# A change to a kernel

A Trainium2 kernel in raw Bass. Each change is traced through the code before it is run; then its result is given, and at the end why.

## The inputs

From the reference program:

~~~python
D_MODEL = 1024
BATCH = 1
SEQ = 512
DEPTH = 2
DEC_BATCH = 8
DEC_SEQ = 4
PAST_LEN = 256
PAGE_SIZE = 128
PLE_DIM = 256
GLA_HEADS = 4
GLA_DK = 64
GLA_DV = 128
GLA_RANK = 16
GLA_GATE_NORM = 16.0
MLSTM_HEADS = 4
MLSTM_DQK = 64
MLSTM_DV = 128
MLSTM_FGATE_BIAS = 3.0
DIFF_HEADS = 4
DIFF_DQK = 64
DIFF_DV = 2 * DIFF_DQK
ROT_DIM = DIFF_DQK // 4
ROPE_THETA = 500000.0
Q_BLOCK = 128
CHUNK = 64
D_FF = -(-8 * D_MODEL // (3 * 256)) * 256
EPS = 1e-6
N_BRANCH = 3
GLA_VW = GLA_HEADS * GLA_DV
MLSTM_VW = MLSTM_HEADS * MLSTM_DV
DIFF_VW = DIFF_HEADS * DIFF_DV
MIX_V = GLA_VW + MLSTM_VW + DIFF_VW
IN_SPLITS = (GLA_HEADS * GLA_DK, GLA_HEADS * GLA_DK, GLA_VW, GLA_VW, GLA_RANK,
             MLSTM_HEADS * MLSTM_DQK, MLSTM_HEADS * MLSTM_DQK, MLSTM_VW, MLSTM_VW, 2 * MLSTM_HEADS,
             2 * DIFF_HEADS * DIFF_DQK, 2 * DIFF_HEADS * DIFF_DQK, DIFF_VW)
D_IN = sum(IN_SPLITS)
kernel_name = 'hybrid_gla_mlstm_diffattn_decode_step'
~~~

The reference program's inputs, by name, type and shape:

~~~text
x_prompt: float32 [1, 512, 1024]
x_sample: float32 [8, 4, 1024]
cache_k: float32 [2, 20, 128, 8, 64]
cache_v: float32 [2, 20, 128, 4, 128]
state_gla: float32 [2, 8, 4, 64, 128]
state_mlstm_c: float32 [2, 8, 4, 64, 128]
state_mlstm_n: float32 [2, 8, 4, 64]
state_mlstm_m: float32 [2, 8, 4]
page_table: int32 [8, 2]
p_prompt: float32 [2, 1, 512, 256]
p_sample: float32 [2, 8, 4, 256]
g_mix: float32 [2, 1024]
w_in: float32 [2, 1024, 4632]
w_gla_gk: float32 [2, 16, 256]
b_gla_gk: float32 [2, 256]
g_gla_norm: float32 [2, 128]
b_mlstm_if: float32 [2, 8]
g_mlstm_norm: float32 [2, 128]
diff_lambda: float32 [2, 4, 64]
g_diff_norm: float32 [2, 128]
w_branch: float32 [2, 1536, 1024]
w_gate: float32 [2, 1024, 3072]
w_out: float32 [2, 1024, 1024]
g_ffn: float32 [2, 1024]
w_ffn_gate: float32 [2, 1024, 2816]
w_ffn_up: float32 [2, 1024, 2816]
w_ffn_down: float32 [2, 2816, 1024]
g_ple: float32 [2, 1024]
w_ple_gate: float32 [2, 1024, 1024]
w_ple_proj: float32 [2, 256, 1024]
g_final: float32 [1024]
~~~

## The kernel

This version passes the check below. Parts that the changes do not touch are left out, as marked.

~~~python
from contextlib import ExitStack
import concourse.bass as bass
from concourse import mybir
F32 = mybir.dt.float32
F32R = mybir.dt.float32r
I32 = mybir.dt.int32
ALU = mybir.AluOpType
ACT = mybir.ActivationFunctionType
AX = mybir.AxisListType
P = 128
D = 1024
KD = D // P
SEQ, DEC_BATCH, DEC_SEQ = 512, 8, 4
NS = DEC_BATCH * DEC_SEQ
T = SEQ + NS
# ... lines 16 to 19 left out
PAGE, PAGES = 128, 2
# ... lines 21 to 30 left out
COL_GLA, COL_LR, COL_ML, COL_IF, COL_DF = 0, 1536, 1552, 3088, 3096
RAW, SPLIT = 4, 2
# ... lines 33 to 41 left out
class Between:
    def __init__(self, piece, total):
        self.piece, self.total, self.n = piece, total, 0
    def __call__(self, count=1):
        for _ in range(min(count, self.total - self.n)):
            self.piece(self.n)
            self.n = self.n + 1
    def rest(self):
        self(self.total - self.n)
def halves(ap):
    return ap.rearrange("p (h n) -> p h n", h=2)
def program(nc, a, c, o):
    ctx = ExitStack()
    with ctx:
# ... lines 56 to 96 left out
        gains = fixed.put("gains", [P, 3, KD])
# ... lines 98 to 130 left out
        A = a_A.again().put("A", [P, 8, T])
        B = a_H.again().put("B", [P, 8, T])
# ... lines 133 to 187 left out
        u_g = t.put("u_g", [P, 2, T])
# ... lines 189 to 214 left out
        def signals(names):
            new = [ctx.enter_context(nc.semaphore(n)) for n in names.split()]
            sems.extend(new)
            return new
        s.const_in, s.io_in, s.io_turned, s.io_copied, s.io_out = signals(
            "const_in io_in io_turned io_copied io_out")
        s.par_in, s.greset_in, s.rreset_in, s.trig_in, s.gst_in, s.mst_in = signals(
            "par_in greset_in rreset_in trig_in gst_in mst_in")
        s.mn_in, s.ptok_in = signals(
            "mn_in ptok_in")
        s.w_in0, s.w_in1, s.w_in2, s.w_in3, s.wh_split, s.wl_split = signals(
            "w_in0 w_in1 w_in2 w_in3 wh_split wl_split")
# ... lines 227 to 246 left out
        s.ml_ab, s.ml_ln, s.ml_f, s.ml_rows, s.ml_ex, s.ml_col_ps = signals(
            "ml_ab ml_ln ml_f ml_rows ml_ex ml_col_ps")
        s.ml_col, s.ml_wi_ps, s.ml_wi, s.ml_kw, s.ml_d_ps, s.ml_d = signals(
            "ml_col ml_wi_ps ml_wi ml_kw ml_d_ps ml_d")
        s.ml_s_ps, s.ml_sd, s.ml_e_ps = signals(
            "ml_s_ps ml_sd ml_e_ps")
        s.ml_n_ps, s.ml_den_ps, s.ml_ad, s.ml_o, s.ml_c_ps, s.ml_c = signals(
            "ml_n_ps ml_den_ps ml_ad ml_o ml_c_ps ml_c")
        s.ml_qn, s.ml_kwm_ready = signals(
            "ml_qn ml_kwm_ready")
        s.rope_ps, s.rope_done, s.lam_sum, s.lam_exp, s.lam_ready = signals(
            "rope_ps rope_done lam_sum lam_exp lam_ready")
        s.sc_ps, s.nm_ready, s.e_ready, s.w_ready, s.wt_ps, s.wt_copied = signals(
            "sc_ps nm_ready e_ready w_ready wt_ps wt_copied")
        s.pv_ps, s.pv_copied = signals(
            "pv_ps pv_copied")
        s.page0, s.page1, s.vpage0, s.vpage1, s.vpage2, s.vpage3 = signals(
            "page0 page1 vpage0 vpage1 vpage2 vpage3")
        s.v_used, s.kt_copied, s.qbd_ready, s.ss_ps, s.ss_nm, s.ss_e = signals(
            "v_used kt_copied qbd_ready ss_ps ss_nm ss_e")
# ... lines 267 to 273 stand in the diff
            "p_ps p_copied ph_ready pl_ready")
        s.f_lin, s.f_silu, s.f_hid, s.fh_ready, s.fl_ready, s.e_lin = signals(
            "f_lin f_silu f_hid fh_ready fl_ready e_lin")
        [s.e_sig] = signals("e_sig")
        s.act_step, s.dve_step, s.y_ps, s.y_ready = signals(
            "act_step dve_step y_ps y_ready")
        s.w_in = [s.w_in0, s.w_in1, s.w_in2, s.w_in3]
# ... lines 281 to 318 left out
        CHUNK, OUT, cc, oo = {}, {}, 0, 0
# ... lines 320 to 325 left out
        def load_chunk(sp, n, view, src):
            if n >= RAW:
                sp.wait_ge(s.wl_split, n - (RAW - 1))
            sp.dma_start(view(raw[n % RAW]), src).then_inc(s.w_in[n % RAW], 16)
        def high_chunk(act, n, kb=KD):
            act.wait_ge(s.w_in[n % RAW], w_count(n, 0, 4))
            if n >= SPLIT:
                act.wait_ge(s.chunk_done, n - (SPLIT - 1))
            act.activation(wH[n % SPLIT][:, 0:kb, :], raw[n % RAW][:, 0:kb, :], ACT.Copy).then_inc(s.wh_split, 1)
        def low_chunk(pool, n, kb=KD):
            pool.wait_ge(s.wh_split, n + 1)
            pool.tensor_tensor(wL[n % SPLIT][:, 0:kb, :], raw[n % RAW][:, 0:kb, :], wH[n % SPLIT][:, 0:kb, :].bitcast(F32),
                               ALU.subtract).then_inc(s.wl_split, 1)
        def both_loop(pool, name, count=12, per=4):
            base = CHUNK[name]
            with pool.Fori(0, count // per) as i:
                for j in range(per):
                    n = base + j
                    pool.wait_ge(s.w_in[n % RAW], w_count(n, i, per))
                    pool.wait_ge(s.chunk_done, n + per * i - (SPLIT - 1))
                    pool.tensor_tensor(wH[n % SPLIT][:, :, :], raw[n % RAW][:, :, :],
                                       ones[:, 0:1].unsqueeze(1).to_broadcast([P, KD, P]), ALU.mult).then_inc(s.wh_split, 1)
                    pool.wait_ge(s.wh_split, n + 1 + per * i)
                    pool.tensor_tensor(wL[n % SPLIT][:, :, :], raw[n % RAW][:, :, :], wH[n % SPLIT][:, :, :].bitcast(F32),
                                       ALU.subtract).then_inc(s.wl_split, 1)
        def w_count(slot_chunk, i, per):
            slot = slot_chunk % RAW
            more = 48 if slot == CHUNK["small"] % RAW and slot_chunk >= CHUNK["small"] else 0
            return 16 * (slot_chunk // RAW + 1) + more + 16 * (per // RAW) * i
        def load_loop(sp, name, count, kb, source, per=4, first=0):
            base = CHUNK[name]
            def turn(i, start):
                for j in range(per):
                    n = base + j + per * i
                    if start + j >= RAW:
# ... lines 361 to 372 stand in the diff
                high_chunk(act, n)
            with act.Fori(1, count // per) as i:
                for j in range(per):
                    n = base + j
                    act.wait_ge(s.w_in[n % RAW], w_count(n, i, per))
                    act.wait_ge(s.chunk_done, n + per * i - (SPLIT - 1))
                    act.activation(wH[n % SPLIT][:, :, :], raw[n % RAW][:, :, :], ACT.Copy).then_inc(s.wh_split, 1)
        def low_loop(pool, name, count, kb, per=4):
            base = CHUNK[name]
            with pool.Fori(0, count // per) as i:
                for j in range(per):
                    n = base + j
                    pool.wait_ge(s.wh_split, n + 1 + per * i)
                    pool.tensor_tensor(wL[n % SPLIT][:, 0:kb(j), :], raw[n % RAW][:, 0:kb(j), :],
                                       wH[n % SPLIT][:, 0:kb(j), :].bitcast(F32), ALU.subtract).then_inc(s.wl_split, 1)
        def blocks_product(pe, n, slot, hi, lo, blocks, start, stop):
            for at, (wk, xk) in enumerate(blocks):
                for w, x in ((wH, hi), (wH, lo), (wL, hi)):
                    for half in range(2):
                        mm = pe.matmul(G[:, slot, half, 0:HALF], w[n % SPLIT][:, wk, :],
# ... lines 393 to 396 left out
        def panel_chunk(pe, n, out, hi, lo, i=0, per=0, before=None):
            pe.wait_ge(s.wl_split, n + 1 + per * i)
            if out >= 2 or per:
                pe.wait_ge(s.out_taken, out - 1 + per * i)
# ... lines 401 to 408 left out
        def panel_piece(pe, name, at):
            j, part = at // 4, at % 4
            n, out = CHUNK[name] + j, OUT[name] + j
            if part == 0:
                pe.wait_ge(s.wl_split, n + 1)
# ... lines 414 to 418 left out
        def panel_loop(pe, name, count, hi, lo, first=0, per=4):
            base, out = CHUNK[name], OUT[name]
# ... lines 421 to 425 left out
        def x_high(act, n, k, sq, gain, h_ready=None):
            if h_ready is not None:
                act.wait_ge(h_ready, k + 1)
            act.activation(xH[:, k, :], h[:, k, :], ACT.Copy, scale=gain[:, k:k + 1]).then_inc(s.xh_ready, 1)
# ... lines 430 to 437 left out
        def norm_factor(act, step, n):
            act.wait_ge(s.stat_ps, n + 1)
            step(act.activation(halves(rB[:, :]), M01, ACT.Ln, scale=1.0 / D, bias=epsc[:, 0:1]))
            act.activation(rB[:, :], rB[:, :], ACT.Exp, scale=-0.5).then_inc(s.r_ready, 1)
# ... lines 442 to 466 left out
        def branch_pe(pe, b, fill):
            for hd in range(HEADS):
                fill(1)
# ... lines 470 to 476 left out
        def branch_act(act, step, b, gate):
            if gate is not None:
                func, src = gate
# ... lines 480 to 482 left out
            for hd in range(HEADS):
                act.wait_ge(s.bn_ps, b * HEADS + hd + 1)
                act.activation(halves(rO[b][:, hd, :]), M01, ACT.Ln, scale=1.0 / DV,
                               bias=epsc[:, 0:1]).then_inc(s.bn_ln, 1)
            act.wait_ge(s.bn_ln, (b + 1) * HEADS)
# ... lines 488 to 494 stand in the diff
            if gate is not None:
                step(ins)
# ... lines 497 to 502 stand in the diff
        def take(dve, out, dst):
            dve.wait_ge(s.chunk_done, out + 1)
            dve.tensor_tensor(halves(dst), out2(out % 2), halves(rB[:, :]), ALU.mult).then_inc(s.out_taken, 1)
        def merge_chunks(b):
            n = CHUNK[f"merge{b}"]
            for q in range(KD // 2):
                yield n + 3 * q, "gate", 2 * q
                yield n + 3 * q + 1, "gate", 2 * q + 1
                yield n + 3 * q + 2, "branch", 2 * q
# ... lines 512 to 515 left out
        with nc.Fori(0, DEPTH) as layer:
            def at(x):
                return x[bass.ds(layer, 1)]
            with nc.Block() as block:
# ... lines 520 to 526 stand in the diff
                    for j in range(2):
                        sp.dma_start(bif[32 + 32 * j:32 + 32 * j + HEADS, :],
                                     at(a["b_mlstm_if"])[:, HEADS * j:HEADS * (j + 1)].rearrange("o p -> p o")).then_inc(s.par_in, 16)
                    sp.dma_start(wgk[:, :], at(a["w_gla_gk"]).rearrange("o r e -> (o r) e")).then_inc(s.par_in, 16)
                    sp.dma_start(lamv[:, :, :], at(a["diff_lambda"]).partition_broadcast(P).rearrange("p o r d -> p (o r) d")
# ... lines 532 to 539 stand in the diff
                    for at_col, col in ((0, COL_LR), (32, COL_IF), (64, COL_IF + HEADS), (96, COL_IF)):
                        sp.dma_start(raw[n % RAW][:, :, at_col:at_col + 32], win[:, :, col:col + 32]).then_inc(s.w_in[n % RAW], 16)
                    sp.dma_start(spill, h[:, :, :]).then_inc(s.spilled, 16)
# ... lines 543 to 546 left out
                    load_loop(sp, "ml", 12, lambda j: KD, lambda i, j: win[:, :, bass.ds(COL_ML + 4 * P * i + P * j, P)])
# ... lines 548 to 552 left out
                    load_df = Between(lambda j: load_chunk(sp, CHUNK["df"] + j, lambda r: r[:, :, :],
                                                           win[:, :, COL_DF + P * j:COL_DF + P * (j + 1)]), 12)
# ... lines 555 to 637 left out
                    load_loop(sp, "down", 4 * KD, lambda j: DOWN_K[j % 4][1],
                              lambda i, j: fd[:, DOWN_K[j % 4][0]:DOWN_K[j % 4][0] + DOWN_K[j % 4][1], bass.ds(2 * P * i + P * (j // 4), P)], per=8)
                    pg = at(a["w_ple_gate"]).rearrange("o (k p) e -> p (o k) e", p=P)
                    pp = at(a["w_ple_proj"]).rearrange("o (k p) e -> p (o k) e", p=P)
                    for q in range(2):
                        load_chunk(sp, CHUNK["ple"] + q, lambda r: r[:, :, :].rearrange("p (k o) n -> p k (o n)", k=KP),
                                   pp[:, :, 4 * P * q:4 * P * (q + 1)])
                    for m in range(KD):
                        load_chunk(sp, CHUNK["ple"] + 2 + m, lambda r: r[:, :, :], pg[:, :, P * m:P * (m + 1)])
# ... lines 647 to 649 left out
                    sp.wait_ge(s.kstore, 16 * 5)
                @block.gpsimd
# ... lines 652 to 660 stand in the diff
                    for n in range(10):
                        low_chunk(pool, CHUNK["ple"] + n)
                def gla_act(act, step):
                    to_tokens_act(act, TOK["gv"], lambda i, n: gv[0:n, i, :, :], HEADS * DV, HEADS)
                    for m in range(2):
# ... lines 666 to 670 left out
                        step(act.activation(g_az[:, :], g_az[:, :], ACT.Exp, scale=-1.0))
                        act.activation(g_az[:, :], g_az[:, :], ACT.Ln, bias=1.0).then_inc(s.gz_ln, 1)
                    act.wait_ge(s.g_b_ready, 2)
                    act.activation(g_E[:, :, :], g_b[:, :, :], ACT.Exp, scale=1.0 / 16).then_inc(s.g_e, 1)
                    act.wait_ge(s.g_qg, 1)
                    act.activation(g_E[:, :, :], g_b[:, :, :], ACT.Exp, scale=-1.0 / 16).then_inc(s.g_e, 1)
                    act.wait_ge(s.g_kg, 2)
                    act.activation(g_E[:, :, :], g_b[:, :, :], ACT.Exp, scale=1.0 / 16).then_inc(s.g_e, 1)
# ... lines 679 to 690 left out
                def gla_dve(dve, step):
                    def ml_out(n):
                        if n == 0:
                            dve.wait_ge(s.spilled, 16)
                        take(dve, OUT["ml"] + n, B[:, n, :] if n < 4 else mvf[:, n - 4, :] if n < 8 else B[:, n - 4, :])
                    taken = Between(ml_out, 12)
# ... lines 697 to 706 left out
                    for m in range(2):
# ... lines 708 to 715 left out
                        dve.tensor_tensor_scan(g_b[:, m, :], g_reset[:, :], g_E[:, m, :], 0.0, ALU.mult,
                                               ALU.add).then_inc(s.g_b_ready, 1)
# ... lines 718 to 730 left out
                    dve.tensor_tensor(g_kg[:, :, :], A[:, 2:4, :], g_E[:, :, :], ALU.mult).then_inc(s.g_kg, 1)
# ... lines 732 to 740 left out
                    dve.tensor_tensor(A[:, 2:4, :], A[:, 2:4, :], g_E[:, :, :], ALU.mult).then_inc(s.g_kd, 1)
# ... lines 742 to 754 left out
                    for n in range(NCH):
# ... lines 756 to 765 left out
                        step(dve.scalar_tensor_tensor(out=g_S[:, n, 0, :], in0=g_S[:, n - 1, 0, :], scalar=g_dec[:, 0, n:n + 1],
                                                      in1=ps[:, 0, :], op0=ALU.mult, op1=ALU.add))
                        dve.scalar_tensor_tensor(out=g_S[:, n, 1, :], in0=g_S[:, n - 1, 1, :], scalar=g_dec[:, 1, n:n + 1],
                                                 in1=ps[:, 1, :], op0=ALU.mult, op1=ALU.add).then_inc(s.g_s, 1)
# ... lines 770 to 774 left out
                    for b in range(DEC_BATCH):
# ... lines 776 to 778 left out
                        step(dve.scalar_tensor_tensor(out=g_Sin[:, b, 0, :], in0=g_Sin[:, b, 0, :], scalar=g_dec[:, 0, n:n + 1],
                                                      in1=ps[:, 0, :], op0=ALU.mult, op1=ALU.add))
                        dve.scalar_tensor_tensor(out=g_Sin[:, b, 1, :], in0=g_Sin[:, b, 1, :], scalar=g_dec[:, 1, n:n + 1],
                                                 in1=ps[:, 1, :], op0=ALU.mult, op1=ALU.add).then_inc(s.g_s, 1)
# ... lines 783 to 789 stand in the diff
                    pe.wait_ge(s.out_taken, 13)
                    for m in range(2):
                        if m:
                            fill(4)
                            pe.wait_ge(s.gz_min, 2)
                            pe.wait_ge(s.gz_abs, 1)
                        for half in range(2):
# ... lines 797 to 803 stand in the diff
                    pe.wait_ge(s.tok_copied, TOK["kd"] + 5)
                    def scores(i):
# ... lines 806 to 812 left out
                    for n in range(NCH):
# ... lines 814 to 816 left out
                        fill(1)
# ... lines 818 to 870 left out
                    pe.wait_ge(s.out_taken, OUT["ml"] + 12)
                    to_tokens_pe(pe, TOK["mv"], [mvf[:, m, :] for m in range(4)])
                    to_tokens_pe(pe, TOK["mk"], [B[:, 2 + m, :] for m in range(2)])
                def mlstm_act(act, step):
# ... lines 875 to 881 left out
                    act.activation(r_en[:, :], r_m[:, :], ACT.Exp, scale=-1.0).then_inc(s.ml_ex, 1)
                    for i, n in enumerate(TILES):
# ... lines 884 to 887 left out
                        for hd in range(HEADS):
                            act.activation(m_D[0:n, hd * n:(hd + 1) * n], M[0:n, 0, hd * n:(hd + 1) * n], ACT.Exp, scale=-1.0,
# ... lines 890 to 896 left out
                    branch_act(act, step, 1, (ACT.Sigmoid, B[:, 4:8, :]))
                def mlstm_dve(dve, step):
                    def df_out(n):
                        if n == 0:
# ... lines 901 to 906 stand in the diff
                    dve.sem_inc(s.ml_rows, 1)
                    taken()
                    step(dve.tensor_scalar(r_F[:, :], r_m[:, :], 0.0, None, ALU.min))
                    dve.wait_ge(s.ml_ln, 1)
                    step(dve.tensor_tensor(r_m[:, :], r_F[:, :], r_en[:, :], ALU.subtract))
# ... lines 912 to 918 stand in the diff
                    for b in range(DEC_BATCH):
                        t0 = SEQ + b * DEC_SEQ
                        step(dve.tensor_tensor_scan(r_g[:, t0:t0 + DEC_SEQ], r_d[:, t0:t0 + DEC_SEQ], r_a[:, t0:t0 + DEC_SEQ],
                                                    m_in[:, b:b + 1], ALU.add, ALU.max))
                    step(dve.tensor_tensor(r_m[:, :], r_F[:, :], r_g[:, :], ALU.add))
# ... lines 924 to 935 left out
                    taken()
# ... lines 937 to 961 left out
                    taken()
# ... lines 963 to 969 left out
                    for i, n in enumerate(TILES):
                        w = HEADS * n
                        if i and n == P:
                            if i > 1:
                                dve.wait_ge(s.ml_den_ps, i)
                            for p in range(2):
                                ins = dve.tensor_scalar(m_qnz[:, 2 * p:2 * p + 2, :], m_qwz[:, 2 * p:2 * p + 2, i * P:(i + 1) * P],
                                                        m_C[:, (i - 1) % 2, p, DV:DV + 1], None, ALU.mult)
# ... lines 978 to 984 stand in the diff
                        if i:
# ... lines 986 to 988 left out
                        if n == P:
# ... lines 990 to 993 left out
                            else:
                                for p in range(2):
                                    ins = dve.scalar_tensor_tensor(out=m_C[:, i % 2, p, :], in0=m_C[:, (i - 1) % 2, p, :],
                                                                   scalar=m_dec[:, p, i:i + 1], in1=ps[:, p, :],
                                                                   op0=ALU.mult, op1=ALU.add)
# ... lines 999 to 1005 left out
                        step(dve.reciprocal(m_ad[:, 0:w], m_ad[:, 0:w]))
                        dve.wait_ge(s.ml_n_ps, i + 1)
                        dve.tensor_tensor(oraw[1][:, :, i * P:i * P + n], M[:, 2, 0:w].rearrange("p (h t) -> p h t", h=HEADS),
                                          m_ad[:, 0:w].rearrange("p (h t) -> p h t", h=HEADS), ALU.mult).then_inc(s.ml_o, 1)
# ... lines 1010 to 1016 stand in the diff
                        ps = M[:, b % 2, 0:2 * (DV + 1)].rearrange("p (q v) -> p q v", q=2)
                        for p in range(2):
                            ins = dve.scalar_tensor_tensor(out=m_Cin[:, b, p, :], in0=m_Cin[:, b, p, :], scalar=m_dec[:, p, n:n + 1],
                                                           in1=ps[:, p, :], op0=ALU.mult, op1=ALU.add)
                            if p == 0:
                                step(ins)
# ... lines 1023 to 1034 stand in the diff
                        for j, row in enumerate((r_a, r_d)):
                            mm = pe.matmul(M[0:n, 0, 8 * i + 4 * j:8 * i + 4 * j + 4], row[:, i * P:i * P + n], ident[0:HEADS, 0:HEADS],
                                           start=True, stop=True)
                    mm.then_inc(s.ml_col_ps, 1)
                    fill(1)
# ... lines 1040 to 1045 left out
                    fill(4)
# ... lines 1047 to 1110 left out
                    fill(2)
                    pe.wait_ge(s.ml_kwm_ready, 1)
                    pe.wait_ge(s.ml_o, 5)
                    for b in range(DEC_BATCH):
# ... lines 1115 to 1120 left out
                        mm.then_inc(s.ml_c_ps, 1)
                        fill(1)
# ... lines 1123 to 1129 stand in the diff
                    for i, n in enumerate(TILES):
                        act.wait_ge(s.tok_ps, TOK["dk"] + i + 1)
# ... lines 1132 to 1139 stand in the diff
                        if n:
                            act.wait_ge(s.w_ready, n)
                        for m in range(2):
                            act.activation(d_e[:, m, 0:width], M[:, m, 0:width], ACT.Exp, bias=d_nm[:, m:m + 1],
# ... lines 1144 to 1150 left out
                    for n in range(PT * HEADS + 1):
                        if n < PT * HEADS:
# ... lines 1153 to 1183 stand in the diff
                    step(dve.tensor_tensor(ghead[:, 2:3], ghead[:, 2:3], lamc[:, 1:2], ALU.mult))
                    step(dve.scalar_tensor_tensor(out=lam[:, 6:7], in0=sign[:, 1:2], scalar=lam[:, 5:6], in1=sign[:, 0:1],
                                                  op0=ALU.mult, op1=ALU.add))
                    dve.wait_ge(s.trig_in, 32)
                    for n in range(8):
# ... lines 1189 to 1194 left out
                        step(dve.tensor_tensor(C[:, n, :], C[:, n, :], d_t1[:, :], ALU.add))
                        dve.sem_inc(s.rope_done, 1)
                        if n in (5, 7):
                            outputs()
# ... lines 1199 to 1212 left out
                    def weights(n):
# ... lines 1214 to 1220 left out
                        dve.scalar_tensor_tensor(out=d_w[:, 0:width], in0=d_e[:, 1, 0:width], scalar=d_rc[:, 1:2],
                                                 in1=d_w[:, 0:width], op0=ALU.mult, op1=ALU.add).then_inc(s.w_ready, 1)
# ... lines 1223 to 1234 left out
                    for g in range(2):
                        outputs(3 + g)
# ... lines 1237 to 1242 left out
                        step(dve.reciprocal(d_rc[:, 0:1], d_l[:, 0:1]))
# ... lines 1244 to 1246 left out
                        for pg in range(PAGES):
                            v = M[:, 1, pg * P:(pg + 1) * P].rearrange("p (j h c t) -> p (j h) t c", j=4, h=HEADS, c=2)
                            step(dve.tensor_reduce(d_wTs[:, pg, :, :, :].rearrange("p j h t -> p (j h) t"), v, AX.X, ALU.add))
                        v = M[0:NS, 1, 2 * P:3 * P].rearrange("p (j h c t) -> p (j h) t c", j=4, h=HEADS, c=2)
                        dve.tensor_reduce(d_wTn[:, :, :, :].rearrange("p j h t -> p (j h) t"), v, AX.X, ALU.add).then_inc(s.st_red, 1)
                        outputs(2)
                        dve.wait_ge(s.sp_ps, g + 1)
# ... lines 1254 to 1261 stand in the diff
                    for n in range(8):
                        if n >= 2:
                            fill(1)
# ... lines 1265 to 1271 left out
                    fill(6)
# ... lines 1273 to 1284 left out
                    def turn(n):
                        i = n // HEADS
                        fill(2)
                        pe.wait_ge(s.w_ready, n + 1)
                        pe.wait_ge(s.tok_copied, TOK["dk"] + 5)
                        if n:
                            pe.wait_ge(s.wt_copied, n)
                        for j in range(i + 1):
                            mm = pe.transpose(M[:, 2, j * P:(j + 1) * P], d_w[:, j * P:(j + 1) * P], ident[:, :])
                        mm.then_inc(s.wt_ps, 1)
# ... lines 1295 to 1313 left out
                    for g in range(2):
                        if g:
                            pe.wait_ge(s.sp_copied, g)
                        for j in range(4):
# ... lines 1318 to 1326 left out
                            pe.wait_ge(s.tok_copied, TOK["page"] + PAGES * (b + 1))
# ... lines 1328 to 1339 left out
                        for pg in range(PAGES):
                            pe.transpose(M[:, 1, pg * P:(pg + 1) * P], d_es[:, pg * P:(pg + 1) * P], ident[:, :])
                        pe.transpose(M[0:NS, 1, 2 * P:3 * P], d_es[:, 2 * P:2 * P + NS], ident[:, :]).then_inc(s.st_ps, 1)
                        fill(1)
                        pe.wait_ge(s.st_red, g + 1)
                        base = 2 * PAGE + NS
                        for hd in range(HEADS):
                            pe.matmul(M[:, 0, base + 16 * hd:base + 16 * (hd + 1)], dv[0:NS, PT, hd, :], d_wTn[:, :, hd, :],
                                      start=(hd == 0), stop=False, skip_group_check=True)
                        for j in range(4):
                            for pg in range(PAGES):
                                n = PAGES * (4 * g + j) + pg
                                pe.wait_ge(s.vpage[n % 2], 16 * (n // 2 + 1))
                                if pg:
                                    fill(1)
                                for hd in range(HEADS):
                                    c0 = base + 16 * hd + DEC_SEQ * j
                                    mm = pe.matmul(M[:, 0, c0:c0 + DEC_SEQ], d_V[:, n % 2, hd * DV:(hd + 1) * DV],
                                                   d_wTs[:, pg, j, hd, :], start=False, stop=(j == 3 and pg == 1),
# ... lines 1359 to 1375 stand in the diff
                    done, u = KD * b + m, u_g[:, m % 2, :]
                    if kind < 2:
                        if at == 0 and b == 0:
                            dve.wait_ge(s.tok_copied, TOK["dv"] + 5)
                        dve.wait_ge(s.chunk_done, n + kind + 1)
                        if done >= 2:
                            dve.wait_ge(s.u_mul, done - 1)
                        dve.tensor_tensor(halves(u), out2(out % 2), halves(rB[:, :]), ALU.mult).then_inc(s.u_lin, 1)
                        dve.wait_ge(s.u_lin, done + 1)
# ... lines 1385 to 1392 stand in the diff
                        dve.wait_ge(s.chunk_done, n + 3)
                    if b == 0:
                        step(dve.tensor_tensor(halves(MG[:, m, :]), out2(out % 2), halves(u), ALU.mult))
                        dve.sem_inc(s.out_taken, 1)
                        dve.sem_inc(s.u_mul, 1)
                    else:
                        step(dve.tensor_tensor(halves(u), out2(out % 2), halves(u), ALU.mult))
                        dve.sem_inc(s.out_taken, 1)
                        dve.tensor_tensor(MG[:, m, :], MG[:, m, :], u, ALU.add).then_inc(s.mg_ready, 1)
                        dve.wait_ge(s.mg_ready, KD * (b - 1) + m + 1)
                        dve.sem_inc(s.u_mul, 1)
                def merge_piece(pe, b, at):
                    c, part = at // 4, at % 4
                    q, kind = c // 3, c % 3
                    n, out = CHUNK[f"merge{b}"] + c, OUT[f"merge{b}"] + 4 * q
                    if part == 0:
                        pe.wait_ge(s.wl_split, n + 1)
                    if at == 8:
                        pe.wait_ge(s.bn_l, b + 1)
                    if kind < 2:
                        out += kind
                        blocks = [(2 * part, 2 * part), (2 * part + 1, 2 * part + 1)]
                        begin, end, hi, lo = part == 0, part == 3, xH, xL
                    else:
                        o, part = part // 2, part % 2
                        out += 2 + o
                        blocks = [(2 * k + o, k) for k in (2 * part, 2 * part + 1)]
                        begin, end, hi, lo = part == 0, part == 1, oH[b], oL[b]
                    if begin:
                        pe.wait_ge(s.out_taken, out - 1)
                    mm = blocks_product(pe, n, out % 2, hi, lo, blocks, begin, end)
                    if end:
                        mm.then_inc(s.first_done if kind == 2 and o == 0 else s.chunk_done, 1)
                def merged_act(act):
                    act.wait_ge(s.chunk_done, CHUNK["merge2"])
# ... lines 1428 to 1431 left out
                    act.dma_start(h[:, :, :], spill).then_inc(s.h_back, 16)
# ... lines 1433 to 1436 left out
                def add_to_h(dve, n, name, sem, gain, per=1):
                    if n == 1:
                        dve.wait_ge(s.h_back, 16)
                    for m in range(KD):
                        dve.wait_ge(s.chunk_done, CHUNK[name] + per * (m + 1))
                        dve.tensor_tensor(halves(h[:, m, :]), out2((OUT[name] + m) % 2), halves(h[:, m, :]), ALU.add).then_inc(sem, 1)
# ... lines 1443 to 1466 left out
                def ffn_act(act):
                    base = CHUNK["ffn"]
                    def high(j, i):
                        n = base + j
                        act.wait_ge(s.w_in[n % RAW], w_count(n, i, 4))
                        act.wait_ge(s.chunk_done, n + 4 * i - (SPLIT - 1))
                        act.activation(wH[n % SPLIT][:, :, :], raw[n % RAW][:, :, :], ACT.Copy).then_inc(s.wh_split, 1)
# ... lines 1474 to 1497 left out
                def ffn_dve(dve):
                    base, out = CHUNK["ffn"], OUT["ffn"]
                    def unit(u, at):
                        dve.wait_ge(s.chunk_done, base + 2 * at + 1)
# ... lines 1502 to 1504 left out
                        dve.wait_ge(s.chunk_done, base + 2 * at + 2)
# ... lines 1506 to 1526 left out
                def ple_act(act):
                    base = CHUNK["ple"]
                    for at in range(2, 2 + KD + 2):
# ... lines 1530 to 1532 left out
                        if m >= 0:
                            act.wait_ge(s.e_lin, m + 1)
                            act.activation(e_g[:, m % 2, :], e_g[:, m % 2, :], ACT.Sigmoid).then_inc(s.e_sig, 1)
# ... lines 1536 to 1541 left out
                def ple_dve(dve, step):
                    out = OUT["ple"]
                    for m in range(KD + 1):
                        if m < KD:
                            dve.wait_ge(s.chunk_done, CHUNK["ple"] + 2 + m + 1)
                            if m >= 2:
                                dve.wait_ge(s.e_mul, m - 1)
# ... lines 1549 to 1551 left out
                        if m:
                            u = m - 1
                            dve.wait_ge(s.e_sig, u + 1)
                            dve.tensor_tensor(e_p[:, u, :], e_p[:, u, :], e_g[:, u % 2, :], ALU.mult).then_inc(s.e_mul, 1)
                            dve.wait_ge(s.e_mul, u + 1)
                            dve.tensor_tensor(h[:, u, :], h[:, u, :], e_p[:, u, :], ALU.add).then_inc(s.h_ple, 1)
                def proj_pe(pe):
                    for q in range(2):
                        n = CHUNK["ple"] + q
                        pe.wait_ge(s.wl_split, n + 1)
# ... lines 1562 to 1568 left out
                def down_pe(pe):
                    def output(m, i, per):
                        for j, (k0, kb) in enumerate(DOWN_K):
                            n = CHUNK["down"] + 4 * m + j
                            pe.wait_ge(s.wl_split, n + 1 + 4 * per * i)
                            if j == 0:
                                pe.wait_ge(s.out_taken, OUT["down"] + m - 1 + per * i)
# ... lines 1576 to 1581 left out
                    with pe.Fori(1, KD // 2) as i:
# ... lines 1583 to 1589 left out
                            if not odd:
                                output(1, i, 2)
# ... lines 1592 to 1598 stand in the diff
                        x_high(act, 0, k, sq0, gains[:, 0, :])
# ... lines 1600 to 1610 stand in the diff
                            high_chunk(act, CHUNK["out"] + SPLIT + m)
                        else:
                            high_chunk(act, CHUNK["ffn"] + m - (KD - SPLIT))
                        x_high(act, 1, m, sq1, gains[:, 1, :], s.h_mix)
                    norm_factor(act, step, 1)
                    ffn_act(act)
                    for n in range(SPLIT, 4 * KD + SPLIT):
                        if n < 4 * KD:
                            high_chunk(act, CHUNK["down"] + n, DOWN_K[n % 4][1])
                        else:
                            high_chunk(act, CHUNK["ple"] + n - 4 * KD)
                        if n % 4 == 1 and n > SPLIT:
                            x_high(act, 2, n // 4 - 1, sq2, gains[:, 2, :], s.h_ffn)
# ... lines 1624 to 1626 left out
                def _(pe):
# ... lines 1628 to 1631 left out
                    panel_chunk(pe, 0, 0, xH, xL, before=x_and_stat)
                    stat(pe, 0, KD - 1, sq0)
# ... lines 1634 to 1646 stand in the diff
                        stat(pe, 1, m - 1, sq1)
                    panel_chunk(pe, CHUNK["ffn"], OUT["ffn"], xH, xL, before=x_there(pe, 1))
                    stat(pe, 1, KD - 1, sq1)
                    stats_done(pe, 1)
                    panel_chunk(pe, CHUNK["ffn"] + 1, OUT["ffn"] + 1, xH, xL)
# ... lines 1652 to 1658 left out
                    for m in range(KD):
                        panel_chunk(pe, CHUNK["ple"] + 2 + m, OUT["ple"] + KD + m, xH, xL, before=x_there(pe, 2) if m == 0 else None)
# ... lines 1661 to 1676 stand in the diff
                    ffn_dve(dve)
                    add_to_h(dve, 2, "down", s.h_ffn, gains[:, 2, :], 4)
# ... lines 1679 to 1794 left out
~~~

## The check

Each version is built for the chip and then run in the instruction-level simulator with its race detector on. The run must end, and the outputs must be finite and agree with the reference within bounds. A version can fail by a data race, a semaphore race, a deadlock, NaN or inf, wrong values, a read of memory that it has not written, or a refusal by the build. The simulator fills memory that was never written with NaN and refuses most reads of bytes that still belong to an earlier tile. The race detector takes semaphore waits and drains, with what follows from them, as order. Queue order serves between TensorE's matmuls and transposes, except in the row-tile case below; on another engine it does not order a compute instruction's write after an earlier compute instruction's read, whatever the distance. It also counts as data races, when nothing orders them, two engines on one PSUM bank and 32-partition quadrant, reads included; two matmuls from different row tiles of one tiling mode into one bank and quadrant; and two Pool instructions in which different Q7 cores both read or both write the same 16 partitions, the cores being counted from each operand's start partition. A wait on an engine's compute instruction covers its earlier compute instructions. Most reads of SBUF or PSUM bytes last written under another tensor's name are refused, padding included.

## Change 1, to the kernel above

~~~diff
--- before.py
+++ after.py
@@ -267,7 +267,7 @@
         s.ss_w, s.st_ps, s.st_red, s.sp_ps, s.sp_copied = signals(
             "ss_w st_ps st_red sp_ps sp_copied")
         s.first_done, s.proj_done, s.proj_taken = signals("first_done proj_done proj_taken")
-        s.e_mul, s.spilled, s.h_back = signals("e_mul spilled h_back")
+        s.e_mul, s.spilled, s.h_back, s.gain_in = signals("e_mul spilled h_back gain_in")
         s.u_lin, s.u_sig, s.u_mul, s.mg_ready, s.mh_ready, s.ml_split = signals(
             "u_lin u_sig u_mul mg_ready mh_ready ml_split")
         s.p_ps, s.p_copied, s.ph_ready, s.pl_ready = signals(
@@ -361,12 +361,8 @@
                         sp.wait_ge(s.wl_split, n - (RAW - 1))
                     k = kb(j)
                     sp.dma_start(raw[(base + j) % RAW][:, 0:k, :], source(i, j)).then_inc(s.w_in[(base + j) % RAW], 16)
-            lead = 1 if base < RAW else 0
-            if lead:
-                turn(0, base)
-            if count // per > lead:
-                with sp.Fori(lead, count // per) as i:
-                    turn(i, RAW)
+            with sp.Fori(1 if base < RAW else 0, count // per) as i:
+                turn(i, RAW)
         def high_loop(act, name, count, per=4):
             base = CHUNK[name]
             for n in range(base + SPLIT, base + per):
@@ -488,7 +484,8 @@
             act.activation(rO[b][:, :, :], rO[b][:, :, :], ACT.Exp, scale=-0.5).then_inc(s.bn_r, 1)
             act.wait_ge(s.bn_o, b + 1)
             act.activation(oH[b][:, :, :], oraw[b][:, :, :], ACT.Copy).then_inc(s.bn_h, 1)
-        def branch_dve(dve, step, b, gate):
+        def branch_dve(dve, step, b, gate, between):
+            between()
             dve.wait_ge(s.bn_r, b + 1)
             ins = dve.scalar_tensor_tensor(out=oraw[b][:, :, :], in0=oraw[b][:, :, :], scalar=ghead[:, b:b + 1],
                                            in1=rO[b][:, :, :], op0=ALU.mult, op1=ALU.mult)
@@ -497,6 +494,7 @@
                 dve.wait_ge(s.bn_gate, b + 1)
                 ins = dve.tensor_tensor(oraw[b][:, :, :], oraw[b][:, :, :], gate, ALU.mult)
             ins.then_inc(s.bn_o, 1)
+            between()
             dve.wait_ge(s.bn_h, b + 1)
             dve.tensor_tensor(oL[b][:, :, :], oraw[b][:, :, :], oH[b][:, :, :].bitcast(F32),
                               ALU.subtract).then_inc(s.bn_l, 1)
@@ -520,7 +518,10 @@
                 @block.sync
                 def _(sp):
                     for j, n in enumerate(("g_mix", "g_ffn", "g_ple")):
-                        sp.dma_start(gains[:, j, :], at(a[n]).rearrange("o (k p) -> p (o k)", p=P)).then_inc(s.par_in, 16)
+                        sp.dma_start(gains[:, j, :], at(a[n]).rearrange("o (k p) -> p (o k)", p=P)).then_inc(s.gain_in, 16)
+                    win = at(a["w_in"]).rearrange("o (k p) e -> p (o k) e", p=P)
+                    for j in range(4):
+                        load_chunk(sp, CHUNK["gla"] + j, lambda r: r[:, :, :], win[:, :, COL_GLA + P * j:COL_GLA + P * (j + 1)])
                     for j, n in enumerate(("g_gla_norm", "g_mlstm_norm", "g_diff_norm")):
                         sp.dma_start(ghead[:, j:j + 1], at(a[n]).rearrange("o p -> p o")).then_inc(s.par_in, 16)
                     sp.dma_start(bgk[:, :], at(a["b_gla_gk"]).rearrange("o (k p) -> p (o k)", p=P)).then_inc(s.par_in, 16)
@@ -532,8 +533,6 @@
                                  ).then_inc(s.par_in, 16)
                     sp.dma_start(lamc[:, :], at(c["lamc"]).rearrange("o p n -> (o p) n")).then_inc(s.par_in, 16)
                     sp.dma_start(m_in[:, :], at(a["state_mlstm_m"]).rearrange("o b h -> h (o b)")).then_inc(s.par_in, 16)
-                    PARS = 16 * 13
-                    win = at(a["w_in"]).rearrange("o (k p) e -> p (o k) e", p=P)
                     load_loop(sp, "gla", 12, lambda j: KD, lambda i, j: win[:, :, bass.ds(COL_GLA + 4 * P * i + P * j, P)])
                     n = CHUNK["small"]
                     sp.wait_ge(s.wl_split, n - (RAW - 1))
@@ -652,9 +651,8 @@
                 def _(pool):
                     low_loop(pool, "gla", 12, lambda j: KD)
                     low_loop(pool, "small", 1, lambda j: KD, per=1)
-                    for name in ("ml", "df", "merge0", "merge1"):
+                    for name in ("ml", "df", "merge0", "merge1", "merge2"):
                         both_loop(pool, name)
-                    low_loop(pool, "merge2", 12, lambda j: KD)
                     low_loop(pool, "out", 8, lambda j: KD)
                     low_loop(pool, "ffn", 2 * KF, lambda j: KD)
                     low_loop(pool, "down", 4 * KD, lambda j: DOWN_K[j % 4][1], per=8)
@@ -783,7 +781,6 @@
                         if b % 2:
                             taken()
                     taken.rest()
-                    branch_dve(dve, step, 0, A[:, 4:8, :])
                 def gla_pe(pe, fill):
                     pe.wait_ge(s.out_taken, 12)
                     to_tokens_pe(pe, TOK["gv"], [gvf[:, m, :] for m in range(4)])
@@ -797,7 +794,7 @@
                             mm = pe.matmul(M[:, half, 0:HALF], wgk[:, m * P:(m + 1) * P], small[0:RANK, half * HALF:(half + 1) * HALF],
                                            start=True, stop=True)
                         mm.then_inc(s.gz_ps, 1)
-                    fill(13)
+                    fill(14)
                     pe.wait_ge(s.g_kd, 1)
                     to_tokens_pe(pe, TOK["kd"], [A[:, 2 + m, :] for m in range(2)])
                     fill(1)
@@ -901,6 +898,7 @@
                             dve.wait_ge(s.gstore, 32)
                         take(dve, OUT["df"] + n, C[:, n, :] if n < 8 else dvf[:, n - 8, :])
                     taken = Between(df_out, 12)
+                    branch_dve(dve, step, 0, A[:, 4:8, :], taken)
                     step(dve.memset(mv[:, :, :, DV:DV + 1], 1.0))
                     step(dve.tensor_scalar(r_a[:, :], small[32:32 + HEADS, :], bif[32:32 + HEADS, 0:1], None, ALU.add))
                     step(dve.tensor_scalar(r_m[:, :], small[64:64 + HEADS, :], bif[64:64 + HEADS, 0:1], None, ALU.add))
@@ -912,7 +910,6 @@
                     dve.wait_ge(s.rreset_in, 16)
                     step(dve.tensor_tensor_scan(r_F[:, :], r_reset[:, :], r_m[:, :], 0.0, ALU.mult, ALU.add))
                     step(dve.tensor_tensor(r_a[:, :], r_a[:, :], r_F[:, :], ALU.subtract))
-                    taken()
                     step(dve.memset(r_d[:, :], 0.0))
                     step(dve.tensor_copy(r_d[:, P:SEQ:P], r_F[:, P - 1:SEQ - P:P]))
                     step(dve.tensor_tensor_scan(r_g[:, 0:SEQ], r_d[:, 0:SEQ], r_a[:, 0:SEQ], 0.0, ALU.add, ALU.max))
@@ -978,7 +975,7 @@
                                 if p == 0:
                                     step(ins)
                             ins.then_inc(s.ml_qn, 1)
-                        if i < 3:
+                        if i in (0, 2):
                             taken()
                         dve.wait_ge(s.ml_s_ps, i + 1)
                         dve.wait_ge(s.ml_d, HEADS * (i + 1))
@@ -1010,7 +1007,7 @@
                     dve.tensor_tensor(m_kwm[:, :, :], m_kw[0:NS, PT, :, :].rearrange("p h d -> p (h d)").unsqueeze(1).to_broadcast(
                         [NS, DEC_BATCH, HEADS * DK]), seqm[:, :].unsqueeze(2).to_broadcast([NS, DEC_BATCH, HEADS * DK]),
                         ALU.mult).then_inc(s.ml_kwm_ready, 1)
-                    taken()
+                    taken(2)
                     for b in range(DEC_BATCH):
                         n = PT + b
                         dve.wait_ge(s.ml_c_ps, n + 1)
@@ -1023,12 +1020,12 @@
                         ins.then_inc(s.ml_c, 1)
                         if b % 4 == 3:
                             taken()
-                    branch_dve(dve, step, 1, B[:, 4:8, :])
+                    branch_dve(dve, step, 1, B[:, 4:8, :], taken)
                     taken.rest()
                 def mlstm_pe(pe, fill):
                     fill(3)
                     branch_pe(pe, 0, fill)
-                    fill(12)
+                    fill(14)
                     pe.wait_ge(s.ml_ex, 1)
                     pe.wait_ge(s.tok_copied, TOK["mk"] + 5)
                     for i, n in enumerate(TILES):
@@ -1123,7 +1120,7 @@
                     fill(2)
                     branch_pe(pe, 1, fill)
                     fill.rest()
-                def attention_act(act, step):
+                def attention_act(act, step, gates):
                     act.wait_ge(s.lam_sum, 1)
                     act.activation(lam[:, 2:4], lam[:, 0:2], ACT.Exp).then_inc(s.lam_exp, 1)
                     to_tokens_act(act, TOK["dv"], lambda i, n: dv[0:n, i, :, :], HEADS * DV, HEADS)
@@ -1132,8 +1129,7 @@
                         if i:
                             act.wait_ge(s.kstore, 16 * i)
                         act.activation(d_kout[0:n, :], M[0:n, 2 + (TOK["dk"] + i) % 2, :], ACT.Copy).then_inc(s.tok_copied, 1)
-                    gates = Between(lambda n: gate_exp(act, n // KD, n % KD), 2 * KD)
-                    gates(1)
+                    gates(2)
                     def exps(n):
                         width = P * (n // HEADS + 1)
                         act.wait_ge(s.nm_ready, n + 1)
@@ -1153,31 +1149,29 @@
                             exps(n)
                         if n:
                             turned(n - 1)
-                        if n % 2 or n == 16:
-                            gates(1)
+                        if n % 4 == 3:
+                            gates(2)
                     for g in range(2):
                         for j in range(4 * PAGES):
                             n = 4 * PAGES * g + j
                             act.wait_ge(s.tok_ps, TOK["page"] + n + 1)
                             if j % PAGES == 0 and n:
                                 act.wait_ge(s.ss_ps, n // PAGES)
-                            if j == 5:
-                                gates(1)
+                            if n == 4 * PAGES + 7:
+                                gates(2)
                             act.activation(d_KT[:, :, (j % PAGES) * PAGE:(j % PAGES + 1) * PAGE],
                                            M[:, 2 + n % 2, :].rearrange("p (h k) -> p h k", h=HEADS), ACT.Copy).then_inc(s.tok_copied, 1)
                         act.wait_ge(s.ss_nm, g + 1)
                         act.activation(d_es[:, :], M[:, 0, 0:2 * PAGE + NS], ACT.Exp, bias=d_nm[:, 0:1],
                                        accum_out=d_l[:, 0:1]).then_inc(s.ss_e, 1)
-                        gates(1)
-                    gates.rest()
+                        gates(2)
                     act.wait_ge(s.sp_copied, 2)
                     branch_act(act, step, 2, None)
-                def attention_dve(dve, step):
+                def attention_dve(dve, step, outputs):
                     for j in range(2):
                         step(dve.tensor_tensor(lamp[:, :], lamv[:, 2 * j, :], lamv[:, 2 * j + 1, :], ALU.mult))
                         step(dve.tensor_reduce(lam[:, j:j + 1], lamp[:, :], AX.X, ALU.add))
                     dve.sem_inc(s.lam_sum, 1)
-                    outputs = Between(lambda n: merge_output(dve, step, n // 16, n % 16), 32)
                     dve.wait_ge(s.lam_exp, 1)
                     step(dve.tensor_tensor(lam[:, 4:5], lam[:, 3:4], lam[:, 2:3], ALU.subtract))
                     step(dve.tensor_tensor(lam[:, 5:6], lam[:, 4:5], lamc[:, 0:1], ALU.subtract))
@@ -1254,8 +1248,8 @@
                         dve.tensor_copy(oraw[2][:, :, SEQ + 16 * g:SEQ + 16 * (g + 1)],
                                         M[:, 0, 2 * PAGE + NS:2 * PAGE + NS + 64].rearrange("p (h t) -> p h t", h=HEADS)
                                         ).then_inc(s.sp_copied, 1)
-                    outputs.rest()
-                    branch_dve(dve, step, 2, None)
+                    outputs(2 * 16 - outputs.n)
+                    branch_dve(dve, step, 2, None, outputs)
                 def attention_pe(pe, fill):
                     pe.wait_ge(s.out_taken, OUT["df"] + 12)
                     to_tokens_pe(pe, TOK["dv"], [dvf[:, m, :] for m in range(4)])
@@ -1359,17 +1353,11 @@
                                                    skip_group_check=True)
                                 mm.then_inc(s.v_used, 1)
                         pe.matmul(M[0:1, 1, 500:502], ones[:, 0:1], ones[:, 0:2], start=True, stop=True).then_inc(s.sp_ps, 1)
-                    fill.rest()
+                    fill(2 * 48 - fill.n)
                     branch_pe(pe, 2, fill)
-                def gate_exp(act, b, m):
+                def gate_sigmoid(act, b, m):
                     act.wait_ge(s.u_lin, KD * b + m + 1)
-                    act.activation(u_g[:, m % 2, :], u_g[:, m % 2, :], ACT.Exp, scale=-1.0).then_inc(s.u_sig, 1)
-                def merge_act(act):
-                    kinds = list(merge_chunks(2))
-                    for at in range(len(kinds) + SPLIT):
-                        high_chunk(act, CHUNK["merge2"] + at)
-                        if at >= SPLIT and kinds[at - SPLIT][1] == "gate":
-                            gate_exp(act, 2, kinds[at - SPLIT][2])
+                    act.activation(u_g[:, m % 2, :], u_g[:, m % 2, :], ACT.Sigmoid).then_inc(s.u_sig, 1)
                 def merge_output(dve, step, b, at):
                     q, kind = at // 4, at % 4
                     n, out, m = CHUNK[f"merge{b}"] + 3 * q, OUT[f"merge{b}"] + at, 2 * q + kind % 2
@@ -1385,8 +1373,6 @@
                         dve.sem_inc(s.out_taken, 1)
                         return
                     dve.wait_ge(s.u_sig, done + 1)
-                    step(dve.tensor_scalar(u, u, 1.0, None, ALU.add))
-                    step(dve.reciprocal(u, u))
                     if kind == 2:
                         dve.wait_ge(s.first_done, done // 2 + 1)
                     else:
@@ -1592,7 +1578,7 @@
                 @block.scalar
                 def _(act):
                     step = Steps(act, s.act_step)
-                    act.wait_ge(s.par_in, 16 * 13)
+                    act.wait_ge(s.gain_in, 16 * 3)
                     high_chunk(act, 0)
                     high_chunk(act, 1)
                     for k in range(KD):
@@ -1600,11 +1586,17 @@
                     norm_factor(act, step, 0)
                     high_loop(act, "gla", 12)
                     high_chunk(act, CHUNK["small"])
+                    act.wait_ge(s.par_in, 16 * 10)
                     gla_act(act, step)
                     mlstm_act(act, step)
-                    attention_act(act, step)
+                    gates = Between(lambda n: gate_sigmoid(act, n // KD, n % KD), 3 * KD)
+                    attention_act(act, step, gates)
+                    gates(2)
                     embed_act(act)
-                    merge_act(act)
+                    gates.rest()
+                    act.wait_ge(s.wl_split, CHUNK["out"])
+                    for j in range(SPLIT):
+                        high_chunk(act, CHUNK["out"] + j)
                     merged_act(act)
                     for m in range(KD):
                         if m < KD - SPLIT:
@@ -1634,13 +1626,15 @@
                     stats_done(pe, 0)
                     panel_chunk(pe, 1, 1, xH, xL)
                     panel_loop(pe, "gla", 12, xH, xL, 2)
+                    pe.wait_ge(s.par_in, 16 * 10)
                     panel_chunk(pe, CHUNK["small"], OUT["small"], xH, xL)
                     gla_pe(pe, Between(lambda n: panel_piece(pe, "ml", n), 48))
                     mlstm_pe(pe, Between(lambda n: panel_piece(pe, "df", n), 48))
-                    attention_pe(pe, Between(lambda n: merge_piece(pe, n // 48, n % 48), 96))
+                    fill = Between(lambda n: merge_piece(pe, n // 48, n % 48), 3 * 48)
+                    attention_pe(pe, fill)
+                    fill(4)
                     embed_pe(pe)
-                    for at_piece in range(48):
-                        merge_piece(pe, 2, at_piece)
+                    fill.rest()
                     panel_chunk(pe, CHUNK["out"], OUT["out"], mH, mL, before=lambda k: pe.wait_ge(s.ml_split, k + 1))
                     for m in range(1, KD):
                         panel_chunk(pe, CHUNK["out"] + m, OUT["out"] + m, mH, mL)
@@ -1661,16 +1655,17 @@
                 @block.vector
                 def _(dve):
                     step = Steps(dve, s.dve_step)
-                    dve.wait_ge(s.par_in, 16 * 13)
+                    dve.wait_ge(s.gain_in, 16 * 3)
                     for k in range(KD):
                         x_low(dve, 0, k, gains[:, 0, :])
+                    dve.wait_ge(s.par_in, 16 * 10)
                     dve.wait_ge(s.r_ready, 1)
                     gla_dve(dve, step)
                     mlstm_dve(dve, step)
-                    attention_dve(dve, step)
+                    outputs = Between(lambda n: merge_output(dve, step, n // 16, n % 16), 48)
+                    attention_dve(dve, step, outputs)
                     embed_dve(dve, step)
-                    for n in range(16):
-                        merge_output(dve, step, 2, n)
+                    outputs.rest()
                     merged_dve(dve)
                     add_to_h(dve, 1, "out", s.h_mix, gains[:, 1, :])
                     dve.wait_ge(s.r_ready, 2)
~~~

### Trace

1. The diff, in order.
 - Signals: adds `gain_in`.
 - `load_loop`: drops the unrolled first turn; the loop starts at trip 1 when `base < RAW`.
 - `branch_dve`: two `between()` calls.
 - Sync: gains go to `gain_in`; four `gla` loads move ahead of the parameters; `PARS` goes.
 - Pool: `merge2` moves from `low_loop` to `both_loop`.
 - `gla_dve`/`mlstm_dve`: branch 0 moves to the start of `mlstm_dve`; the `taken` calls are re-spread.
 - PE: `fill(13)` becomes 14 and `fill(12)` becomes 14.
 - Attention: gates go in pairs; `outputs` and `fill` run on into merge2.
 - Gate: Exp, add and reciprocal become one `ACT.Sigmoid`.
 - ACT, PE, DVE streams: `par_in` 16*10, a `wl_split` wait, `rest()` calls.

2. Parameter counts. `par_in` now gets ghead 3, bgk 1, bif 2, wgk 1, lamv 1, lamc 1 and m_in 1: 10 DMAs, 160, equal to `16 * 10`. `gain_in` gets 3, 48. It is made by `signals`, so it joins `sems`.
 Does anything read parameters before the later wait? ACT runs `high_chunk`, `x_high` (gains), `norm_factor` (epsc) and `high_loop`, then waits before `gla_act`. DVE's `x_low` takes gains and then waits for 160. PE waits before the small chunk, ahead of `wgk`. These waits order the printed reads. A use of `PARS` in left-out lines is not visible; the printed waits use literals.

3. First loads. `load_chunk` with n = 0..3 is below `RAW`: no wait, one increment of 16 on each `w_in`. `load_loop` "gla" then runs i = 1, 2: n = 4 waits `wl_split` 1 and n = 11 waits 8. Twelve loads, each slot three times; `w_count(11,0,4)` = 48 agrees. Other bases start at trip 0 with `start = RAW`, as before.

4. Pool on merge2. Could two engines' increments of `wh_split` meet one wait? Pool now raises it for ml through merge2. ACT's next raise is for "out", behind `act.wait_ge(s.wl_split, CHUNK["out"])`, which only the last merge2 low half meets. ACT then splits out+0 and out+1, the two that the old loop's extra `SPLIT` trips made. Pool's `low_loop` "out" waits on those. Both orders are closed by that wait. Pool's operands in `both_loop` are SBUF ones, of the form already used for merge0.

5. Branch 0 and df on DVE. `between()` takes df0 before `bn_r`: `gstore` 32, then `chunk_done`. PE has fill(3) plus head 0's fill(1), so chunk 0 ends at piece 3, and PE needs nothing from DVE's branch for it.
 Is C[:, 0] written while GLA readers are still at work? The chunk's completion covers PE's earlier matmuls, and `gstore` covers the state store. C's placement is left out, so an overlay on branch 0's operands cannot be checked.
 df1 follows `bn_o`; it needs piece 7, from `fill(14)`.

6. PE df pieces: 3 + 4 + 14 = 21. Piece 20 opens chunk 5 and, assuming the usual out-1 wait, needs df0..df3 taken. DVE: two in the branch, one after `ml_rows`, one at the first later bare `taken()`: four. The old count was 19 pieces, needing three taken, with the third at that same place. The dependence has the same shape and DVE reaches it under the same condition.
 The next `taken()` takes df4 (20 pieces, there). fill(1) and fill(4) give 26; chunk 6 at piece 24 needs df4, taken there.
 Tiles: df6 at i=0 needs 28; df7 at i=2 needs 32.

7. `taken(2)` takes df8 and df9, so needs 40 pieces while PE's b loop may be held by `ml_c`. Let h be the fills in the left-out tile loop. PE has 28+h before b=0 and perhaps 30+h before it must have `ml_c`. PE may not open piece 36 before df7. So 30+h must reach 40: h must be at least 10. b=3's df10 needs 44 and b=7's df11 needs 48. The total then closes at 48, but h itself is not printed.
 GLA: 4+14 = 18 against 17. Piece 17 lies inside chunk 4 (16..19), so that fill meets no new `out_taken` wait; later pieces come one earlier, against takes left out.

8. Gate pairs. A pair q needs outputs 4q and 4q+1. The first `gates(2)` needs outputs 0 and 1, done at rope n=5 and 7 before DVE needs `exps`. At n=3, 7, 11, 15 the counts needed are 6, 10, 14, 18. If DVE makes one output a turn (left out), it has 2+4, 2+8, 2+12, 2+16: exact fits.
 g=0: `outputs(3)` gives 21 and `outputs(2)` gives 23; ACT's gates 10, 11 need 22, and output 22 needs only gate 10.
 g=1: `outputs(4)` gives 27; output 26 needs gate 12, run at n=15, whose u_lin comes from output 24. PE must reach page 15 without opening output 28; its left-out fills decide, as they did when gate 12 stood at j=5.
 End: gates 14, 15 need outputs 28, 29. Output 29 is in `outputs(2 * 16 - outputs.n)`, after `sp_ps`, which needs no further ACT work in printed lines. Gates total 2+8+2+2+2 = 16.

9. Into merge2. `fill(2 * 48 - fill.n)` ends merge1, branch_pe's four fills are pieces 0..3, and `fill(4)` is 4..7. Piece 8 holds `bn_l` 3: it lies after `embed_pe`, and DVE raises it in branch 2.
 Output 32 needs chunk 0 and `u_mul` 15; 16 have been given. Output 33 needs chunk 1, supplied by `fill(4)`, whose piece 4 waits for output 31. ACT's `gates(2)` then sees u_lin 17 and 18. The rest interleave gate, then output, as before; kinds 2 and 3 wait `u_sig` after both kinds 0 and 1. `u_g` lives across embed; an overlay there would be in left-out allocation lines.

10. Gate value. Exp(-u), +1, reciprocal equals Sigmoid(u). DVE waits `u_sig` before reading u; ACT waits `u_lin` before its in-place write; the next DVE write waits `u_mul`. The removed steps were needed only for the removed operations. The Trainium skill (ScalarE: Activation LUTs) budgets sigmoid at 40 ULP, small beside usual bounds.

11. Weighing. No printed line breaks: counts close and the engine handover of `wh_split` is held. The riskiest change is the longer PE lead against DVE's takes in mLSTM and attention; a slip there would be a deadlock. The riskiest new access, DVE's early C[:, 0] write, is closed against PE by `dve.wait_ge(s.chunk_done, out + 1)` and against the store by `gstore` 32. The piece counts match exact-fit schedules, so a pass is the forecast.

Verdict before the run: it passes the check (chance of passing: 71 in 100).

### Result

The version passed the check.

## Why change 1 passed

A near version failed with a semaphore race:

~~~text
SemaphoreRace: Activation (I-2536) increments semaphore 117:wh_split from 73 to 74 and is not ordered after Pool (I-1932)'s wait for it >= 73, which can be met by Pool (I-1928) (incremented it to 73) and also by this update: on hardware the wait may pass after either.
~~~

From that version to this one:

~~~diff
--- before.py
+++ after.py
@@ -1595,4 +1595,5 @@
                     embed_act(act)
                     gates.rest()
+                    act.wait_ge(s.wl_split, CHUNK["out"])
                     for j in range(SPLIT):
                         high_chunk(act, CHUNK["out"] + j)
~~~

The weak point is `wh_split`, which two engines raise in turn, as they did before; the change moves the handover from Pool to ACT from merge2 to "out". With merge2 in `both_loop`, Pool raises it for each merge2 chunk and waits for its own raise; ACT raises it again at "out". By the printed order and counts of Pool's loops, "out" is chunk 73 (12 gla, 1 small, 12 each of ml, df and three merges), so the last merge2 chunk is 72 and Pool waits there for `wh_split` 73.

The new `act.wait_ge(s.wl_split, CHUNK["out"])` holds ACT until `wl_split` is 73. Only Pool's low half of chunk 72 makes that, and it stands after the wait for 73.

The near version lacks that line. `high_chunk` for chunk 73 then waits only for its load and for `chunk_done` 72, which says nothing about chunk 72's halves. Its message is exactly this: ACT takes `wh_split` 73 to 74 without being ordered after Pool's wait for 73, which Pool's I-1928 should meet. The rule for a `>=` wait and increments of 1, as here, is that an increment which a wait did not count must be ordered after that wait or after the increments that the wait counted; here it is ordered after neither. What the unordered raise would do on a chip is not run.

The trace in hindsight. The forecast was right. Step 4 decided it: it asked whether two engines' raises of `wh_split` could meet one wait, and closed it with the line that the near version lacks. Step 11 ranked the PE lead and the C write as riskier, but step 4's closure stands.

Steps 5, 7, 8 and 9 rested partly on left-out lines: the placement of C, the tile fills h, one output a turn, the fills before page 15, and the overlay of `u_g`. For the checker, the pass settles these doubts: no race or deadlock appeared. It does not confirm the value of h.

To carry over. When a loop moves the raising of a shared semaphore from one engine to another, find the last wait on the old raiser's count and check that the next engine's first raise is ordered after that wait, or after the raises that it counted, not merely after a neighbouring count such as `chunk_done`.
